# Two-layer transformer forward pass with window and top-k attention, gated MLP

A Trainium2 kernel in Tile, and a series of changes to it. Each change is traced through the code, then its result is given.

The kernel normalizes 512 tokens of width 1024 and runs two layers of projections, rotary embedding, window attention with sinks (kind "a"), indexed top-k attention (kind "b"), an output projection, a gated MLP and a gated side input. Most matmuls split each operand into a high and a low `F32R` part and add the cross products in PSUM; ScalarE makes most of the high parts, and VectorE or GpSimd subtracts to make the low ones. Most weights are streamed through the pools `wst` and `wsp` by `w_pump`, most activation tiles live in 28 `slots` and 12 `tmp` tiles, and all PSUM tiles share eight banks under one tag. Python generators driven by `Order` interleave projections, scores, values and top-k in code order, with `later` postponing transposes. Dependencies tracked on the tiles order the engines.

## The inputs

The reference program's inputs, by name, type and shape:

~~~text
x: float32 [1, 512, 1024]
p: float32 [2, 1, 512, 256]
positions: int32 [1, 512]
ln_in_g: float32 [1024]
ln_in_b: float32 [1024]
w_in: float32 [2, 1024, 1704]
attn_sinks: float32 [2, 8]
idx_k_g: float32 [2, 32]
idx_k_b: float32 [2, 32]
w_o: float32 [2, 1024, 1024]
ln1_g: float32 [2, 1024]
ln1_b: float32 [2, 1024]
w_gu: float32 [2, 1024, 5632]
w_down: float32 [2, 2816, 1024]
w_pg: float32 [2, 1024, 1024]
w_pp: float32 [2, 256, 1024]
ln2_g: float32 [2, 1024]
ln2_b: float32 [2, 1024]
~~~

## The kernel

This version passes the check below.

~~~python
import math
from contextlib import ExitStack
import numpy as np
import concourse.bass as bass
import concourse.tile as tile
from concourse import mybir
from concourse._compat import with_exitstack
F32 = mybir.dt.float32
F32R = mybir.dt.float32r
I32 = mybir.dt.int32
AF = mybir.ActivationFunctionType
OP = mybir.AluOpType
L = 2
S = 512
D = 1024
NT = S // 128
KT = D // 128
HD = 64
NH = 8
IH = 8
ID = 32
TOPK = 128
FF = 2816
PD = 256
EPS = 1e-5
ALPHA = (2 * L) ** 0.25
NEG = -1e30
TAKEN = -3e38
THETA = 10000.0
QA, KA, QB, KB, QI, NIN = 0, 512, 768, 1280, 1408, 1704
NSLOT, NTMP = 28, 12
D_GI, D_K, D_Q, AHEAD = 9.0, 8.0, 10.0, 2
IDX_PACE, NSTART, R_MAIN, R_TOP = 1.5, 2, 0.75, 0.001
LAG, FILL = dict(a=1, b=2), {2: 6, 5: -2}
QS = [("a", 0), ("a", 1), ("b", 0), ("b", 1)]
class Order:
    def __init__(self):
        self.now = 0.0
        self.held = []
    def later(self, delay, fn):
        self.held.append((self.now + delay, fn))
    def tick(self, cost):
        self.now += cost
        while self.held and self.held[0][0] <= self.now:
            self.held.pop(0)[1]()
    def flush(self):
        while self.held:
            self.held.pop(0)[1]()
    def run(self, *streams):
        live = [[0.0, n, g, r] for n, (g, r) in enumerate(streams)]
        while live:
            live.sort(key=lambda e: e[:2])
            for e in live:
                try:
                    c = next(e[2])
                except StopIteration:
                    live.remove(e)
                    break
                if c is not None:
                    c, pace = c if isinstance(c, tuple) else (c, c)
                    e[0] += pace / e[3]
                    self.tick(c)
                    break
            else:
                assert self.held, "every stream waits"
                self.held.pop(0)[1]()
@with_exitstack
def hybrid_kernel(ctx: ExitStack, tc: tile.TileContext, x, p, positions, ln_in_g, ln_in_b, w_in,
                  attn_sinks, idx_k_g, idx_k_b, w_o, ln1_g, ln1_b, w_gu, w_down, w_pg, w_pp,
                  ln2_g, ln2_b, inv_freq, out):
    nc = tc.nc
    PE, V, A, G, SP = nc.tensor, nc.vector, nc.scalar, nc.gpsimd, nc.sync
    const = ctx.enter_context(tc.tile_pool(name="const", bufs=1))
    wst = ctx.enter_context(tc.tile_pool(name="wst", bufs=3))
    wsp = ctx.enter_context(tc.tile_pool(name="wsp", bufs=5))
    slots = ctx.enter_context(tc.tile_pool(name="slots", bufs=NSLOT))
    tmp = ctx.enter_context(tc.tile_pool(name="tmp", bufs=NTMP))
    small = ctx.enter_context(tc.tile_pool(name="small", bufs=4))
    psum = ctx.enter_context(tc.tile_pool(name="psum", bufs=1, space=bass.MemoryType.PSUM))
    order = Order()
    def bank(tag, bufs, dt=F32):
        return psum.tile([128, 512], dt, name="bank", tag="bank", bufs=8)
    def acc():
        return bank("acc", 4)
    def slot(dt=F32R):
        return slots.tile([128, 512], dt, name="slot", tag="slot")
    def t2k(dt=F32):
        return tmp.tile([128, 512], dt, name="t2k", tag="t2k")
    def sm(n, name):
        return small.tile([128, n], F32, name=name, tag=name)
    def bcast_row(dst, src_ap, off, n):
        return SP.dma_start(dst, bass.AP(tensor=src_ap.tensor, offset=src_ap.offset + off, ap=[[0, 128], [1, n]]))
    posi = const.tile([128, NT], I32, name="posi")
    invf = const.tile([128, 48], F32, name="invf")
    posf = const.tile([128, NT], F32, name="posf")
    sink = const.tile([128, L, NH], F32, name="sink")
    nsink = const.tile([128, L, NH], F32, name="nsink")
    ikg = const.tile([128, L, ID], F32, name="ikg")
    ikb = const.tile([128, L, ID], F32, name="ikb")
    fh = const.tile([128, KT, S], F32R, name="fh")
    fl = const.tile([128, KT, S], F32R, name="fl")
    xt = []
    for t in range(NT):
        xt.append(const.tile([128, D], F32, name=f"x{t}"))
    idf = const.tile([128, 128], F32, name="idf")
    idr = const.tile([128, 128], F32R, name="idr")
    def load_x(t):
        for c in (slice(0, 512), slice(512, D)) if t == 0 else (slice(0, D),):
            SP.dma_start(xt[t][:, c], x[0, t * 128:(t + 1) * 128, c])
    gb4 = t2k()
    for i, row in enumerate((ln_in_g, ln_in_b)):
        SP.dma_start(gb4[2 * i:2 * i + 2], bass.AP(tensor=row.tensor, offset=row.offset, ap=[[512, 2], [1, 512]]))
    load_x(0)
    A.dma_start(posi, bass.AP(tensor=positions.tensor, offset=positions.offset, ap=[[1, 128], [128, NT]]))
    A.dma_start(invf, bass.AP(tensor=inv_freq.tensor, offset=inv_freq.offset, ap=[[0, 128], [1, 48]]))
    gb = {}
    def load_gb(key, g_ap, b_ap, off):
        g_t = const.tile([128, D], F32, name="lng", tag="lng")
        b_t = const.tile([128, D], F32, name="lnb", tag="lnb")
        for dst, src in ((g_t, g_ap), (b_t, b_ap)):
            tc.keep_in_program_order(bcast_row(dst, src, off, D))
        gb[key] = (g_t, b_t)
    wq = []
    def plan(a, *cols, extra=False):
        wq.append((a, cols, extra))
    def rows(w, k, a, c0, c1):
        return w[k * 128:(k + a) * 128, c0:c1]
    def plan_down(w, f):
        wq.append(("raw", w, f))
        for name in ("11", "t1", "21", "t2", "22", "t3", "t4"):
            wq.append(("op", name, name == "t4"))
    GROUPS = ((0, 1), (2, 3), (4, 5), (6, 7), (8, 9), (10,))
    for l in range(L):
        for k, a in ((0, 3), (3, 3), (6, 2)):
            plan(a, rows(w_in[l], k, a, QI, NIN))
        for k in range(0, KT, 2):
            plan(2, rows(w_in[l], k, 2, KA, KA + 256), rows(w_in[l], k, 2, KB, KB + 128))
        for c in (QA, QA + 256, QB, QB + 256):
            for k in range(0, KT, 4):
                plan(4, rows(w_in[l], k, 4, c, c + 256))
        for k0 in (0, 4):
            for h in range(2):
                for k in range(k0, k0 + 4, 2):
                    plan(2, rows(w_o[l], k, 2, h * 512, (h + 1) * 512))
        for fs in GROUPS:
            for f in fs:
                for c in (f * 256, FF + f * 256):
                    for k in range(0, KT, 4):
                        plan(4, rows(w_gu[l], k, 4, c, c + 256))
            if len(fs) == 2:
                plan_down(w_down[l], fs[0])
            else:
                for h in range(2):
                    plan(2, rows(w_down[l], 2 * fs[0], 2, h * 512, (h + 1) * 512))
        for h in range(2):
            for k in range(0, KT, 2):
                plan(2, rows(w_pg[l], k, 2, h * 512, (h + 1) * 512), extra=h == 1)
            plan(2, rows(w_pp[l], 0, 2, h * 512, (h + 1) * 512), extra=h == 1)
    wst_live, w_live = {}, {}
    W_AHEAD, ST_AHEAD = 5, 3
    X_AT = {1: 1, 3: 2, 4: 3}
    wpos = dict(dma=0, split=0, use=0, room=W_AHEAD)
    quarter = {}
    def w_dma(i):
        if wq[i][0] == "op":
            return
        if wq[i][0] == "raw":
            _, w, f = wq[i]
            for q in ("11", "12", "21", "22"):
                h = int(q[1]) - 1
                quarter[q] = [slot(F32) for _ in range(2)]
                for j in range(2):
                    r = (2 * (f + j) + int(q[0]) - 1) * 128
                    SP.dma_start(quarter[q][j], w[r:r + 128, h * 512:(h + 1) * 512])
            return
        a, cols, _ = wq[i]
        n = sum(ap.shape[1] for ap in cols)
        st = wst.tile([128, 1024], F32, name="wst", tag="wst")
        sv = st[:, :a * n].rearrange("p (a n) -> p a n", a=a)
        o = 0
        for ap in cols:
            SP.dma_start(sv[:, :, o:o + ap.shape[1]], ap.rearrange("(a p) n -> p a n", p=128))
            o += ap.shape[1]
        wst_live[i] = st
        if i in X_AT:
            load_x(X_AT[i])
    def w_split(i):
        if wq[i][0] == "raw":
            return
        if wq[i][0] == "op":
            src = quarter[wq[i][1]]
            wpos["room"] -= 1
            w = wsp.tile([128, 2, 1024], F32R, name="wsp", tag="wsp")
            w = w.rearrange("p s (a n) -> p s a n", a=2)
            for j in range(2):
                A.copy(w[:, 0, j], src[j])
                G.tensor_tensor(w[:, 1, j], src[j], w[:, 0, j], OP.subtract)
            if wq[i][1] == "11":
                quarter["t4"] = src
            if wq[i][1] == "t1":
                with tc.issue_after(quarter["after"]):
                    for t4, b, t2 in zip(quarter["t4"], quarter["21"], quarter["t2"]):
                        V.tensor_tensor(t4, b, t2, OP.subtract)
            w_live[i] = [[w[:, r, j] for j in range(2)] for r in range(2)]
            return
        a, cols, extra = wq[i]
        n = sum(ap.shape[1] for ap in cols)
        st = wst_live.pop(i)
        if extra:
            w = [[slot()[:, :n] for _ in range(a)] for _ in range(2)]
            for k in range(a):
                A.copy(w[0][k], st[:, k * n:(k + 1) * n])
                V.tensor_tensor(w[1][k], st[:, k * n:(k + 1) * n], w[0][k], OP.subtract)
            w_live[i] = w
        else:
            wpos["room"] -= 1
            w = wsp.tile([128, 2, 1024], F32R, name="wsp", tag="wsp")
            A.copy(w[:, 0, :a * n], st[:, :a * n])
            G.tensor_tensor(w[:, 1, :a * n], st[:, :a * n], w[:, 0, :a * n], OP.subtract)
            w = w[:, :, :a * n].rearrange("p s (a n) -> p s a n", a=a)
            w_live[i] = [[w[:, r, k] for k in range(a)] for r in range(2)]
    def w_sums(after):
        q = quarter
        q["after"] = after
        q["t1"], q["t2"] = ([t2k() for _ in range(2)] for _ in range(2))
        with tc.issue_after(after):
            for j in range(2):
                V.tensor_tensor(q["t1"][j], q["12"][j], q["11"][j], OP.subtract)
                V.tensor_tensor(q["t2"][j], q["22"][j], q["t1"][j], OP.subtract)
                V.tensor_tensor(q["12"][j], q["22"][j], q["12"][j], OP.subtract)
        q["t3"] = q["12"]
    def w_pump():
        while True:
            go = False
            staged = sum(e[0] != "op" for e in wq[wpos["split"]:wpos["dma"]])
            if wpos["dma"] < len(wq) and staged < ST_AHEAD:
                w_dma(wpos["dma"])
                wpos["dma"] += 1
                go = True
            i = wpos["split"]
            if i < wpos["dma"] and (wpos["room"] or wq[i][0] == "raw" or wq[i][2] is True and wq[i][0] != "op"):
                w_split(i)
                wpos["split"] += 1
                go = True
            if not go:
                return
    def w_take():
        i = wpos["use"]
        if wq[i][0] == "raw":
            i += 1
        wpos["use"] = i + 1
        assert i in w_live, (i, wpos)
        return w_live.pop(i)
    def w_rel():
        wpos["room"] += 1
        w_pump()
    def mm3(o, sh, sl, mh, ml, start, stop, again=False):
        PE.matmul(o, sh, mh, start=start, stop=False, skip_group_check=again)
        PE.matmul(o, sh, ml, start=False, stop=False, skip_group_check=again)
        PE.matmul(o, sl, mh, start=False, stop=stop, skip_group_check=again)
    jp = const.tile([128, 128], I32, name="jp")
    G.iota(jp, pattern=[[1, 128]], base=0, channel_multiplier=-1)
    V.tensor_scalar(idf, jp, 0.0, None, op0=OP.is_equal)
    V.tensor_copy(idr, idf)
    causal = const.tile([128, S], F32, name="causal")
    G.memset(causal[:, :S - 128], 0.0)
    V.tensor_scalar(causal[:, S - 128:], jp, 0.0, NEG, op0=OP.is_gt, op1=OP.mult)
    win = const.tile([128, 256], F32, name="win")
    V.tensor_scalar(win[:, :128], jp, 0.0, NEG, op0=OP.is_le, op1=OP.mult)
    V.tensor_copy(win[:, 128:], causal[:, S - 128:])
    gb_in = []
    for i in range(4):
        ps = bank("gb", 4)
        PE.matmul(ps, idf[:4, i, None].to_broadcast([4, 128]), gb4[:4], start=True, stop=True)
        gb_in.append(ps)
    def tok(t):
        return slice(t * 128, (t + 1) * 128)
    def rstd_of(var, n=1, more=None):
        v = sm(n, f"lnv{n}")
        s = sm(n, f"lns{n}")
        t = sm(n, f"lnt{n}")
        d = 1 if more is None else D
        if more is None:
            V.tensor_scalar(v, var, EPS, None, op0=OP.add)
        else:
            V.tensor_scalar(v, var, more, D * EPS, op0=OP.add, op1=OP.add)
        V.tensor_scalar(s.bitcast(I32), v.bitcast(I32), -0.5, float(0x5F3759DF + (math.frexp(d)[1] - 1) * 2 ** 22),
                        op0=OP.mult, op1=OP.add)
        V.tensor_scalar(v, v, -0.5 / d, None, op0=OP.mult)
        for _ in range(3):
            for i in range(n):
                c = slice(i, i + 1)
                V.tensor_scalar(t[:, c], s[:, c], s[:, c], v[:, c], op0=OP.mult, op1=OP.mult)
                V.tensor_scalar(s[:, c], t[:, c], 1.5, s[:, c], op0=OP.add, op1=OP.mult)
        return s
    stats = {}
    def ln_stats(t, h):
        if h == 0:
            stats[t] = small.tile([128, 2, 6], F32, name="bst", tag="bst")
        V.bn_stats(stats[t][:, h, :], xt[t][:, h * 512:(h + 1) * 512])
    def ln_in(t):
        mv = sm(2, "bmv")
        for h in range(2):
            ln_stats(t, h)
        V.bn_aggr(mv, stats.pop(t))
        halves = [xt[t][:, h * 512:(h + 1) * 512] for h in range(2)]
        for h, c in enumerate(halves):
            V.scalar_tensor_tensor(c, c, mv[:, 0:1], gb_in[h], op0=OP.subtract, op1=OP.mult)
        rs = rstd_of(mv[:, 1:2])
        for h, c in enumerate(halves):
            V.scalar_tensor_tensor(c, c, rs, gb_in[2 + h], op0=OP.mult, op1=OP.add)
    def ln_apply(t, key):
        g_t, b_t = gb[key]
        mv = sm(2, "bmv")
        V.bn_aggr(mv, stats.pop(t))
        lo, hi = slice(0, 512), slice(512, D)
        G.tensor_scalar(xt[t][:, hi], xt[t][:, hi], mv[:, 0:1], None, op0=OP.subtract)
        G.tensor_tensor(xt[t][:, hi], xt[t][:, hi], g_t[:, hi], OP.mult)
        V.scalar_tensor_tensor(xt[t][:, lo], xt[t][:, lo], mv[:, 0:1], g_t[:, lo], op0=OP.subtract, op1=OP.mult)
        rs = rstd_of(mv[:, 1:2])
        for c in (lo, hi):
            V.scalar_tensor_tensor(xt[t][:, c], xt[t][:, c], rs, b_t[:, c], op0=OP.mult, op1=OP.add)
            SP.dma_start(out[0, t * 128:(t + 1) * 128, c], xt[t][:, c])
    def ln_sums(t, sums, key):
        g_t, b_t = gb[key]
        nm, var = sm(1, "lnm"), sm(2, "lnvar")
        V.tensor_scalar(nm, sums[:, 0:1], sums[:, 1:2], -1.0 / D, op0=OP.add, op1=OP.mult)
        for h in range(2):
            A.activation(t2k(), xt[t][:, h * 512:(h + 1) * 512], AF.Square, bias=nm, accum_out=var[:, h:h + 1])
        V.scalar_tensor_tensor(xt[t], xt[t], nm, g_t, op0=OP.add, op1=OP.mult)
        rs = rstd_of(var[:, 0:1], more=var[:, 1:2])
        V.scalar_tensor_tensor(xt[t], xt[t], rs, b_t, op0=OP.mult, op1=OP.add)
    def to_features(t):
        ts = slice(t * 128, (t + 1) * 128)
        for j in range(KT // 4):
            ps = bank("tp", 2)
            for i in range(4):
                k = 4 * j + i
                PE.transpose(ps[:, i * 128:(i + 1) * 128], xt[t][:, k * 128:(k + 1) * 128], idf)
            pv = ps.rearrange("p (a n) -> p a n", a=4)
            A.copy(fh[:, 4 * j:4 * j + 4, ts], pv)
            V.tensor_tensor(fl[:, 4 * j:4 * j + 4, ts], pv, fh[:, 4 * j:4 * j + 4, ts], OP.subtract)
    G.tensor_copy(posf, posi)
    tab64 = const.tile([128, NT, 2, 64], F32, name="tab64")
    tab32 = const.tile([128, NT, 2, 32], F32, name="tab32")
    def split_bits(v, bits):
        e = math.floor(math.log2(abs(v)))
        q = 2.0 ** (e - bits + 1)
        return math.floor(v / q) * q
    def rotary():
        n = NT * 48
        ang, kk, aa, pr = t2k(), t2k(), t2k(), t2k()
        a3 = ang[:, :n].rearrange("p (t f) -> p t f", t=NT)
        G.tensor_tensor(a3, posf[:, :, None].to_broadcast([128, NT, 48]),
                        invf[:, None, :].to_broadcast([128, NT, 48]), OP.mult)
        magic = 1.5 * 2.0 ** 23
        for period, bits, terms in ((2 * math.pi * 4096, 7, 6), (2 * math.pi, 11, 4)):
            G.tensor_scalar(kk[:, :n], ang[:, :n], 1.0 / period, magic, op0=OP.mult, op1=OP.add)
            G.tensor_scalar(kk[:, :n], kk[:, :n], magic, None, op0=OP.subtract)
            rest = period
            for i in range(terms):
                c = split_bits(rest, bits) if i < terms - 1 else float(np.float32(rest))
                rest -= c
                G.tensor_scalar(pr[:, :n], kk[:, :n], -c, None, op0=OP.mult)
                G.tensor_tensor(ang[:, :n], pr[:, :n], ang[:, :n], OP.add)
        lim = 3.1415925
        G.tensor_scalar(ang[:, :n], ang[:, :n], lim, -lim, op0=OP.min, op1=OP.max)
        A.activation(aa[:, :n], ang[:, :n], AF.Sin)
        A.activation(kk[:, :n], ang[:, :n], AF.Sin, scale=0.5)
        G.tensor_tensor(kk[:, :n], kk[:, :n], kk[:, :n], OP.mult)
        G.tensor_scalar(kk[:, :n], kk[:, :n], -2.0, 1.0, op0=OP.mult, op1=OP.add)
        s3 = aa[:, :n].rearrange("p (t f) -> p t f", t=NT)
        c3 = kk[:, :n].rearrange("p (t f) -> p t f", t=NT)
        for tab, f0, h in ((tab64, 0, 32), (tab32, 32, 16)):
            A.copy(tab[:, :, 0, :h], c3[:, :, f0:f0 + h])
            A.copy(tab[:, :, 0, h:], c3[:, :, f0:f0 + h])
            A.copy(tab[:, :, 1, :h], s3[:, :, f0:f0 + h])
            G.tensor_scalar(tab[:, :, 1, h:], s3[:, :, f0:f0 + h], -1.0, None, op0=OP.mult)
    w_pump()
    ln_in(0)
    rotary()
    bcast_row(ikg.rearrange("p a b -> p (a b)"), idx_k_g, 0, L * ID)
    bcast_row(ikb.rearrange("p a b -> p (a b)"), idx_k_b, 0, L * ID)
    bcast_row(sink.rearrange("p a b -> p (a b)"), attn_sinks, 0, L * NH)
    V.tensor_scalar(nsink, sink, -1.0, None, op0=OP.mult)
    def rope(src, t, n, d, hi, lo, dup, each=False, top=None):
        h = d // 2
        tab = tab64 if d == 64 else tab32
        tab = tab[:, t:t + n] if each else tab[:, t, None].to_broadcast([128, n, 2, d])
        t12 = t2k()[:, :2 * n * d].rearrange("p (n c d) -> p n c d", n=n, c=2)
        V.tensor_tensor(t12, src[:, :, None].to_broadcast([128, n, 2, d]), tab, OP.mult)
        t1, t2 = t12[:, :, 0], t12[:, :, 1]
        G.tensor_tensor(t1.rearrange("p n (u i) -> p n u i", u=2), t1.rearrange("p n (u i) -> p n u i", u=2),
                        t2.rearrange("p n (u i) -> p n u i", u=2)[:, :, ::-1], OP.add)
        s = t1 if dup == 1 else t1[:, :, None, :].to_broadcast([128, n, dup, d])
        (top or A.copy)(hi, s)
        G.tensor_tensor(lo, s, hi, OP.subtract)
    def turn(dst, src, n):
        ps = bank("tp", 2, F32R)
        for i in range(n):
            PE.transpose(ps[:, i * 128:(i + 1) * 128], src[:, i * 128:(i + 1) * 128], idr)
        A.copy(dst, ps[:, :n * 128])
    ALL = ((0, 1), (2, 3))
    TAIL = ((0,), (1,), (2,), (3,))
    def from_f(t, k):
        return fh[:, k, tok(t)], fl[:, k, tok(t)]
    def take(n):
        return [w_take() for _ in range(n)]
    def project(ws, n, blocks, lhs, done, rel=0):
        ks = [(i, r, len(w[0])) for i, w in enumerate(ws) for r in range(len(w[0]))]
        ps = [acc() for _ in blocks]
        for k, (i, r, a) in enumerate(ks):
            for o, t in zip(ps, blocks):
                mm3(o[:, :n], *lhs(t, k), ws[i][0][r], ws[i][1][r], k == 0, k == len(ks) - 1)
            if i < rel and r == a - 1:
                w_rel()
            yield 3 * len(blocks) * 0.218 * n / 512
        for o, t in zip(ps, blocks):
            done(t, o)
    for l in range(L):
        kT = {(c, s): slot() for c in range(3) for s in range(2)}
        kiT = slot()
        qiT, qT, work, wi, vt, vb, ma = {}, {}, {}, {}, {}, {}, {}
        ready = set()
        kin, kmv = {}, {}
        def gi_out(t, ps):
            u = t % 2
            if u == 0:
                kin[t] = sm(2 * ID, "kin").rearrange("p (u d) -> p u d", u=2)
                kmv[t] = sm(4, "kmv").rearrange("p (u d) -> p u d", u=2)
            st = sm(6, "kst6")
            V.tensor_copy(kin[t - u][:, u], ps[:, 256:288])
            V.bn_stats(st, ps[:, 256:288])
            V.bn_aggr(kmv[t - u][:, u], st)
            qs = []
            if t > 0:
                wi[t] = small.tile([128, IH], F32, name="wi", tag="wi", bufs=4)
                V.tensor_scalar(wi[t], ps[:, 288:296], IH ** -0.5 * ID ** -0.5, None, op0=OP.mult)
                qs = [slot(), slot()]
                r1 = ps[:, :256].rearrange("p (n d) -> p n d", n=IH)
                for j in range(2):
                    qv = qs[j].rearrange("p (n u s d) -> p n u s d", n=4, u=2, s=2)
                    rope(r1[:, 4 * j:4 * j + 4], t, 4, ID, qv[:, :, :, 0], qv[:, :, :, 1], 2, top=G.tensor_copy)
            if u == 1:
                t0 = t - 1
                kn, mv = kin[t0], kmv[t0]
                rs = rstd_of(mv[:, :, 1], 2)
                for i in range(2):
                    V.scalar_tensor_tensor(kn[:, i], kn[:, i], mv[:, i, 0:1], ikg[:, l], op0=OP.subtract, op1=OP.mult)
                    V.scalar_tensor_tensor(kn[:, i], kn[:, i], rs[:, i:i + 1], ikb[:, l], op0=OP.mult, op1=OP.add)
                ks = slot()
                iv = ks[:, :256].rearrange("p (t s u d) -> p t s u d", t=2, s=2, u=2)
                rope(kn, t0, 2, ID, iv[:, :, 0], iv[:, :, 1], 2, each=True, top=G.tensor_copy)
            def turns():
                if u == 1:
                    turn(kiT[:, t0 * 128:(t + 1) * 128], ks, 2)
                    ready.add(("ki", t0))
                for j, q in enumerate(qs):
                    qiT[t, j] = slot()
                    turn(qiT[t, j], q, 4)
                ready.add(("i", t))
                order.tick(0.6)
            order.later(D_GI, turns)
        def kv_out(t, ps):
            vt[t] = slot(F32)
            G.memset(vt[t][:, :320], 0.0)
            vb[t] = slot()
            G.memset(vb[t][:, :320].bitcast(F32), 0.0)
            kss = []
            for c0, n, o in ((0, 2, 0), (2, 1, 256)):
                ks = slot()
                kv = ks[:, :n * 256].rearrange("p (n s u d) -> p n s u d", n=n, s=2, u=2)
                rope(ps[:, o:o + n * 64].rearrange("p (n d) -> p n d", n=n), t, n, HD, kv[:, :, 0], kv[:, :, 1], 2)
                for i in range(n):
                    v = o + (n + i) * 64
                    if c0 + i < 2:
                        A.copy(vt[t][:, 64 + 128 * (c0 + i):128 * (c0 + i + 1)], ps[:, v:v + 64])
                    else:
                        A.copy(vb[t][:, 64:128], ps[:, v:v + 64])
                        V.tensor_tensor(vb[t][:, 192:256], ps[:, v:v + 64], vb[t][:, 64:128], OP.subtract)
                kss.append((c0, n, ks))
            def turns():
                for c0, n, ks in kss:
                    pt = bank("tp", 2, F32R)
                    for i in range(2 * n):
                        PE.transpose(pt[:, i * 128:(i + 1) * 128], ks[:, i * 128:(i + 1) * 128], idr)
                    for i in range(2 * n):
                        A.copy(kT[c0 + i // 2, i % 2][:, tok(t)], pt[:, i * 128:(i + 1) * 128])
                ready.add(("k", t))
                order.tick(0.4)
            order.later(D_K, turns)
        def q_out(kind, g):
            def f(t, ps):
                qs = slot()
                qv = qs.rearrange("p (n s d) -> p n s d", n=4, s=2)
                rope(ps[:, :256].rearrange("p (n d) -> p n d", n=4), t, 4, HD, qv[:, :, 0], qv[:, :, 1], 1)
                def turns():
                    qo = slot()
                    turn(qo, qs, 4)
                    qT[kind, t, g] = qo
                    ready.add((kind, t, g))
                    order.tick(0.3)
                order.later(D_Q, turns)
            return f
        def wait(*keys):
            while not all(k in ready for k in keys):
                yield None
        def index():
            for t in range(1, NT):
                yield from wait(("i", t), *[("ki", b) for b in range(0, t + 1, 2)])
                nk = (t + 1) * 128
                work[t] = const.tile([128, nk], F32, name=f"work{t}", tag=f"work{t}")
                for h in range(IH):
                    ps = bank("sc", 2)
                    PE.matmul(ps[:, :nk], qiT[t, h // 4][:, (h % 4) * 128:(h % 4 + 1) * 128], kiT[:, :nk],
                              start=True, stop=True)
                    A.activation(ps[:, :nk], ps[:, :nk], AF.Relu)
                    V.scalar_tensor_tensor(work[t], ps[:, :nk], wi[t][:, h:h + 1],
                                           causal[:, S - nk:] if h == 0 else work[t], op0=OP.mult, op1=OP.add)
                    yield 0.22 * nk / 512, IDX_PACE
                ready.add(("w", t))
        def topk():
            for t in range(1, NT):
                yield from wait(("w", t))
                w = work[t]
                for _ in range(TOPK // 8):
                    m8 = sm(8, "m8")
                    V.max(m8, w)
                    V.match_replace(w, m8, w, TAKEN)
                    yield 1e-3
                V.tensor_scalar(w, w, TAKEN / 2, NEG, op0=OP.is_gt, op1=OP.mult)
                ready.add(("s", t))
        def scores(kind, t, g, st):
            if kind == "a":
                k0, nk, c = max(0, t - 1) * 128, (256 if t else 128), g
                mask = win if t else win[:, 128:]
                yield from wait((kind, t, g), *[("k", b) for b in range(max(2, t + 1))])
            else:
                k0, nk, c = 0, (t + 1) * 128, 2
                yield from wait((kind, t, g), *[("k", b) for b in range(max(2, t + 1))], *[("s", t)] * (t > 0))
                mask = work[t] if t else causal[:, S - 128:]
            nn = max(nk, 256)
            per = 512 // nn
            ng, sums = sm(4, "ng"), sm(4, "sums")
            es = []
            for j in range(4):
                if j % per == 0:
                    ps, e = bank("sc", 2), t2k()
                o = j % per * nn
                for s in range(2):
                    PE.matmul(ps[:, o:o + nn], qT[kind, t, g][:, j * 128:(j + 1) * 128], kT[c, s][:, k0:k0 + nn],
                              start=(s == 0), stop=(s == 1))
                es.append(e[:, o:o + nk])
                far = nsink[:, l, 4 * g + j:4 * g + j + 1] if kind == "a" else 3e38
                V.tensor_tensor_reduce(es[j], ps[:, o:o + nk], mask, -HD ** -0.5, far, op0=OP.add, op1=OP.min,
                                       accum_out=ng[:, j:j + 1])
                yield 0.44 * nn / 512
            for j in range(4):
                A.activation(es[j], es[j], AF.Exp, bias=ng[:, j:j + 1], scale=-1.0, accum_out=sums[:, j:j + 1])
            if kind == "a":
                ek = sm(4, "ek")
                G.tensor_tensor(ek, sink[:, l, 4 * g:4 * g + 4], ng, OP.add)
                A.activation(ek, ek, AF.Exp)
                G.tensor_tensor(sums, sums, ek, OP.add)
            V.reciprocal(sums, sums)
            rb = small.tile([128, 256], F32, name="rb", tag="rb", bufs=3)
            G.tensor_copy(rb.rearrange("p (j d) -> p j d", j=4), sums[:, :, None].to_broadcast([128, 4, 64]))
            st.extend([es, rb, k0 // 128, nk // 128])
        def values(kind, t, g, st):
            es, rb, b0, nb = st
            c = g if kind == "a" else 2
            o = acc()[:, :256].rearrange("p (a n) -> p a n", a=2)
            pts = {}
            lag, cost = LAG[kind], (0.65 if kind == "b" else 0.87)
            if kind == "b":
                yield from wait("x read")
            def pv(b):
                for u in range(2):
                    if kind == "b":
                        h, lo = vb[b0 + b][:, 64 - 64 * u:192 - 64 * u], vb[b0 + b][:, 192 - 64 * u:320 - 64 * u]
                        mm3(o, h, lo, pts[b][0][:, u], pts[b][1][:, u], b == 0 and u == 0, b == nb - 1 and u == 1)
                        continue
                    f = 64 + 128 * c - 64 * u
                    PE.matmul(o, vt[b0 + b][:, f:f + 128], pts[b][:, u], start=b == 0 and u == 0,
                              stop=b == nb - 1 and u == 1)
            for b in range(nb):
                ps = bank("tp", 2)
                for j in range(4):
                    PE.transpose(ps[:, j * 128:(j + 1) * 128], es[j][:, b * 128:(b + 1) * 128], idf)
                if kind == "b":
                    pp = [t2k(F32R) for _ in range(2)]
                    A.copy(pp[0], ps)
                    V.tensor_tensor(pp[1], ps, pp[0], OP.subtract)
                    pts[b] = [pt.rearrange("p (a u n) -> p u a n", a=2, u=2) for pt in pp]
                else:
                    pt = t2k()
                    A.copy(pt, ps)
                    pts[b] = pt.rearrange("p (a u n) -> p u a n", a=2, u=2)
                yield 0.44
                if b >= lag:
                    pv(b - lag)
                    yield cost
            pr = bank("tp", 2)
            for a in range(2):
                PE.transpose(pr[:, a * 128:(a + 1) * 128], rb[:, a * 128:(a + 1) * 128], idf)
            tt = t2k()
            rr, of = (tt[:, i * 256:(i + 1) * 256].rearrange("p (a n) -> p a n", a=2) for i in range(2))
            A.copy(rr, pr[:, :256].rearrange("p (a n) -> p a n", a=2))
            yield 0.44
            for b in range(max(0, nb - lag), nb):
                pv(b)
                yield cost
            V.tensor_tensor(of, o, rr, OP.mult)
            if kind == "a":
                m = ma[t, g] = slot().rearrange("p (s a n) -> p s a n", s=2, a=2)
                hi, lo = m[:, 0], m[:, 1]
            else:
                k = 4 + 2 * g
                hi, lo = fh[:, k:k + 2, tok(t)], fl[:, k:k + 2, tok(t)]
            A.copy(hi, of)
            G.tensor_tensor(lo, of, hi, OP.subtract)
            ready.add(("m" + kind, t, g))
        units = [("a", t, g) for g in range(2) for t in range(NT)] + [("b", t, g) for t in range(NT) for g in range(2)]
        def attention():
            st = {}
            for i in range(len(units) + AHEAD):
                gs = []
                if i in FILL:
                    yield 0.0, FILL[i]
                if i < len(units):
                    st[i] = []
                    gs.append(scores(*units[i], st[i]))
                if i >= AHEAD:
                    gs.append(values(*units[i - AHEAD], st.pop(i - AHEAD)))
                while gs:
                    none = True
                    for g in list(gs):
                        try:
                            c = next(g)
                        except StopIteration:
                            gs.remove(g)
                            none = False
                            continue
                        if c is not None:
                            none = False
                            yield c
                    if none:
                        yield None
        def res_out(h, scale, norm=None, stat=False):
            c = slice(h * 512, (h + 1) * 512)
            def f(t, ps):
                if stat:
                    if h == 0:
                        stats[t] = sm(2, "lnsum")
                    V.tensor_tensor_reduce(xt[t][:, c], ps, xt[t][:, c], 1.0, 0.0, op0=OP.add, op1=OP.add,
                                           accum_out=stats[t][:, h:h + 1])
                elif scale is None:
                    V.tensor_tensor(xt[t][:, c], ps, xt[t][:, c], OP.add)
                else:
                    V.scalar_tensor_tensor(xt[t][:, c], xt[t][:, c], scale, ps, op0=OP.mult, op1=OP.add)
                if norm is not None:
                    ln_sums(t, stats.pop(t), norm)
            return f
        def from_ma(t, k):
            m = ma[t, k // 2]
            return m[:, 0, k % 2], m[:, 1, k % 2]
        def queries(kind, g):
            ws = take(2)
            for b in ALL:
                yield from project(ws, 256, b, from_f, q_out(kind, g), 2 * (b is ALL[-1]))
        def start():
            ws = take(3)
            for t in range(NT):
                if l == 0 or t == 3:
                    to_features(t)
                    yield 0.9
                if l == 0 and t + 1 < NT:
                    ln_in(t + 1)
                yield from project(ws, 296, (t,), from_f, gi_out, 3 * (t == 3))
            ws = take(4)
            for b in ALL:
                yield from project(ws, 384, b, from_f, kv_out, 4 * (b is ALL[-1]))
            for q in QS[:NSTART]:
                yield from queries(*q)
        def rest():
            for q in QS[NSTART:]:
                yield from queries(*q)
            ready.add("x read")
            yield from wait(*[("ma", t, g) for t in range(NT) for g in range(2)])
            for h in range(2):
                ws = take(2)
                for b in ALL:
                    yield from project(ws, 512, b, from_ma, res_out(h, ALPHA), 2 * (b is ALL[-1]))
        order.run((start(), 1.0), (index(), 1.0))
        load_gb(("1", l), ln1_g, ln1_b, l * D)
        order.run((rest(), R_MAIN), (attention(), 1.0), (topk(), R_TOP))
        order.flush()
        wo = [take(2), take(2)]
        def last_o():
            for b in TAIL:
                for h in range(2):
                    yield from project(wo[h], 512, b, lambda t, k: from_f(t, k + 4),
                                       res_out(h, None, ("1", l) if h == 1 else None, True), 2 * (b is TAIL[-1]))
        order.run((last_o(), 1.0))
        load_gb(("2", l), ln2_g, ln2_b, l * D)
        def gate_up(first, made):
            ps = {}
            ws = take(4)
            def product(j, f, k, r):
                wh, wl = (ws[2 * j + k // 4][s][k % 4][:, f * 128:(f + 1) * 128] for s in range(2))
                mm3(ps[j, f][:, r], wh, wl, fh[:, k, r], fl[:, k, r], k == 0, k == KT - 1)
            def finish(f):
                a = t2k()
                A.activation(a, ps[0, f], AF.Silu)
                V.tensor_tensor(a, ps[1, f], a, OP.mult)
                made(f, a)
            if first:
                to_features(0)
                to_features(1)
                for j in range(2):
                    ps[j, 0], ps[j, 1] = acc(), acc()
                    for k in range(KT):
                        for f in range(2):
                            product(j, f, k, slice(0, 256))
                    to_features(2 + j)
            r = slice(256, 512) if first else slice(0, 512)
            for f in range(2):
                if (0, f) not in ps:
                    ps[0, f] = acc()
            for k in range(KT):
                for f in range(2):
                    product(0, f, k, r)
                if k % 4 == 3:
                    w_rel()
            for f in range(2):
                if (1, f) not in ps:
                    ps[1, f] = acc()
                for k in range(KT):
                    product(1, f, k, r)
                    if f == 1 and k % 4 == 3:
                        w_rel()
                finish(f)
        def parts(src, pair=None):
            h = pair or [slot()[:, :src.shape[1]] for _ in range(2)]
            A.copy(h[0], src)
            end = V.tensor_tensor(h[1], src, h[0], OP.subtract)
            return h, end.ins
        def factors(r):
            lo, hi = slice(0, 256), slice(256, 512)
            def made(f, a):
                r[f] = a
                if f == 0:
                    a11 = slot()
                    r["11"], _ = parts(a[:, lo], [a11[:, lo], a11[:, hi]])
                    r["q"] = t2k()
                    V.tensor_tensor(r["q"][:, lo], a[:, lo], a[:, hi], OP.subtract)
                    return
                e, o = r.pop(0), r.pop(1)
                q1, q2 = t2k(), r.pop("q")
                s12 = [slot(), slot()]
                V.tensor_tensor(q1[:, lo], e[:, hi], o[:, hi], OP.add)
                r["s1"], _ = parts(q1[:, lo], [p[:, lo] for p in s12])
                odd, _ = parts(o)
                V.tensor_tensor(q1[:, hi], q1[:, lo], e[:, lo], OP.subtract)
                r["s2"], _ = parts(q1[:, hi], [p[:, hi] for p in s12])
                V.tensor_tensor(q2[:, hi], o[:, lo], q1[:, hi], OP.subtract)
                s34, r["end"] = parts(q2)
                for name, src, c in (("12", odd, lo), ("22", odd, hi), ("s3", s34, lo), ("s4", s34, hi)):
                    r[name] = [p[:, c] for p in src]
            return made
        def down(hs, first):
            seen = set()
            def add(half, h, ps):
                for u in range(2):
                    t = 2 * half + u
                    res_out(h, ALPHA if first and (t, h) not in seen else None)(t, ps[u])
                    seen.add((t, h))
            def product(left, w, ps, fs, new, stop):
                for u in range(2):
                    c = slice(u * 128, (u + 1) * 128)
                    for f in fs:
                        sh, sl = hs[f][left]
                        mm3(ps[u], sh[:, c], sl[:, c], w[0][f], w[1][f], new and f == 0, stop and f == 1, True)
            pa, pc, pb = ([acc(), acc()] for _ in range(3))
            three = tuple(zip(("11", "s1", "12"), take(3), (pa, pc, pb), ((0, 0), (1, 1), (0, 0))))
            for f in range(2):
                for left, w, ps, out in three:
                    product(left, w, ps, (f,), True, True)
                    if f == 1:
                        w_rel()
                        add(*out, ps)
            for left, ps, out in (("s2", pa, (0, 1)), ("s4", pc, (0, 1)), ("s3", pa, (1, 1)), ("22", pa, (1, 0))):
                w = w_take()
                product(left, w, ps, (0, 1), False, True)
                w_rel()
                add(*out, ps)
        for gi, fs in enumerate(GROUPS):
            hs = []
            for f in fs:
                if len(fs) == 2:
                    hs.append({})
                    gate_up(f == 0, factors(hs[-1]))
                    if f == fs[0]:
                        w_sums(hs[0]["end"])
                else:
                    gate_up(False, lambda f, a: hs.append(parts(a)[0]))
                if gi == 1 and f == fs[0]:
                    pT = {}
                    for k in range(2):
                        ps = bank("tp", 2)
                        for t in range(NT):
                            o = t % 2 * 256 + k * 128
                            PE.transpose(ps[:, tok(t)], pin[t // 2][:, o:o + 128], idf)
                        pT[k] = [slot(), slot()]
                        A.copy(pT[k][0], ps)
                        V.tensor_tensor(pT[k][1], ps, pT[k][0], OP.subtract)
            if gi == 0:
                pin = [slot(F32), slot(F32)]
                for i in range(2):
                    SP.dma_start(pin[i].rearrange("p (t n) -> p t n", t=2),
                                 p[l, 0, i * 256:(i + 1) * 256].rearrange("(t p) n -> p t n", p=128))
            if len(fs) == 2:
                down(hs, gi == 0)
                continue
            for h in range(2):
                ps = [acc() for _ in range(NT)]
                n = len(hs)
                for j in range(n):
                    if j % 2 == 0:
                        w = w_take()
                    for t in range(NT):
                        mm3(ps[t], hs[j][0][:, tok(t)], hs[j][1][:, tok(t)], w[0][j % 2], w[1][j % 2],
                            j == 0, j == n - 1)
                    if j % 2 == 1:
                        w_rel()
                for t in range(NT):
                    res_out(h, None)(t, ps[t])
        wg = [take(5) if h == 0 else None for h in range(2)]
        for b in TAIL:
            for h in range(2):
                if wg[h] is None:
                    wg[h] = take(5)
                ws = wg[h]
                c = slice(h * 512, (h + 1) * 512)
                ps = [acc() for _ in b]
                pq = [bank("sc", 2) for _ in b]
                for k in range(KT):
                    w = ws[k // 2]
                    for i, t in enumerate(b):
                        mm3(ps[i], *from_f(t, k), w[0][k % 2], w[1][k % 2], k == 0, k == KT - 1)
                    if b is TAIL[-1] and h == 0 and k % 2 == 1:
                        w_rel()
                for k in range(2):
                    w = ws[4]
                    for i, t in enumerate(b):
                        mm3(pq[i], pT[k][0][:, tok(t)], pT[k][1][:, tok(t)], w[0][k], w[1][k], k == 0, k == 1)
                if b is TAIL[-1] and h == 0:
                    w_rel()
                for i, t in enumerate(b):
                    a = t2k()
                    A.activation(a, ps[i], AF.Sigmoid)
                    V.tensor_tensor(a, pq[i], a, OP.mult)
                    if l == L - 1:
                        V.tensor_tensor(xt[t][:, c], xt[t][:, c], a, OP.add)
                        ln_stats(t, h)
                        if h == 1:
                            ln_apply(t, ("2", l))
                    else:
                        if h == 0:
                            stats[t] = sm(2, "lnsum")
                        V.tensor_tensor_reduce(xt[t][:, c], xt[t][:, c], a, 1.0, 0.0, op0=OP.add, op1=OP.add,
                                               accum_out=stats[t][:, h:h + 1])
                        if h == 1:
                            ln_sums(t, stats.pop(t), ("2", l))
            if l < L - 1 and b == (2,):
                to_features(0)
                to_features(1)
        if l < L - 1:
            to_features(2)
_INS = ["x", "p", "positions", "ln_in_g", "ln_in_b", "w_in", "attn_sinks", "idx_k_g", "idx_k_b", "w_o",
        "ln1_g", "ln1_b", "w_gu", "w_down", "w_pg", "w_pp", "ln2_g", "ln2_b"]
def kernel(**inputs):
    import concourse.bacc as _bacc
    from concourse.bass_utils import run_bass_kernel_spmd as _run
    nc = _bacc.Bacc("TRN2", target_bir_lowering=False, num_devices=1)
    arrays, args = {}, []
    ins = [(n, np.ascontiguousarray(np.asarray(inputs[n]))) for n in _INS]
    inv = np.concatenate([THETA ** -(np.arange(h, dtype=np.float32) / np.float32(h)).astype(np.float64)
                          for h in (HD // 2, ID // 2)]).astype(np.float32)
    for name, a in ins + [("inv_freq", inv)]:
        arrays[f"in_{name}_dram"] = a
        args.append(nc.dram_tensor(f"in_{name}_dram", a.shape, mybir.dt.from_np(a.dtype), kind="ExternalInput").ap())
    o = nc.dram_tensor("out_0_dram", (1, S, D), F32, kind="ExternalOutput").ap()
    with tile.TileContext(nc, schedule_with_timeline_sim=True) as tc:
        hybrid_kernel(tc, *args, o)
    r = _run(nc, [arrays], core_ids=[0])
    return r.results[0]["out_0_dram"]
~~~

## The check

Each version is built for the chip and then run in the instruction-level simulator with its race detector on. The run must end, and the outputs must be finite and agree with the reference within bounds. A version can fail by a data race (a PSUM bank conflict among them), a semaphore race, a deadlock, NaN or inf, wrong values, a read of memory that it has not written, or a refusal by the build. The simulator fills memory that was never written with NaN and refuses most reads of bytes that still belong to an earlier tile. Tile gives a tile its slot at its first write; tiles of one tag take their slots in the order in which the code first writes them, while other ready work may be reordered; a deadlock over slots is found when the kernel is built.

## Change 1, to the kernel above

~~~diff
--- before.py
+++ after.py
@@ -29,7 +29,7 @@
 THETA = 10000.0
 QA, KA, QB, KB, QI, NIN = 0, 512, 768, 1280, 1408, 1704
 NSLOT, NTMP = 28, 12
-D_GI, D_K, D_Q, AHEAD = 9.0, 8.0, 10.0, 2
+D_GI, D_K, D_Q, D_LOW, AHEAD = 9.0, 8.0, 10.0, 1.5, 2
 IDX_PACE, NSTART, R_MAIN, R_TOP = 1.5, 2, 0.75, 0.001
 LAG, FILL = dict(a=1, b=2), {2: 6, 5: -2}
 QS = [("a", 0), ("a", 1), ("b", 0), ("b", 1)]
@@ -37,8 +37,8 @@
     def __init__(self):
         self.now = 0.0
         self.held = []
-    def later(self, delay, fn):
-        self.held.append((self.now + delay, fn))
+    def later(self, delay, fn, soon=False):
+        self.held.insert(0 if soon else len(self.held), (self.now + delay, fn))
     def tick(self, cost):
         self.now += cost
         while self.held and self.held[0][0] <= self.now:
@@ -262,6 +262,9 @@
     G.iota(jp, pattern=[[1, 128]], base=0, channel_multiplier=-1)
     V.tensor_scalar(idf, jp, 0.0, None, op0=OP.is_equal)
     V.tensor_copy(idr, idf)
+    swap = const.tile([128, 128], F32R, name="swap")
+    V.tensor_copy(swap[:, :64], idf[:, 64:])
+    V.tensor_copy(swap[:, 64:], idf[:, :64])
     causal = const.tile([128, S], F32, name="causal")
     G.memset(causal[:, :S - 128], 0.0)
     V.tensor_scalar(causal[:, S - 128:], jp, 0.0, NEG, op0=OP.is_gt, op1=OP.mult)
@@ -471,13 +474,13 @@
                 ks = slot()
                 kv = ks[:, :n * 256].rearrange("p (n s u d) -> p n s u d", n=n, s=2, u=2)
                 rope(ps[:, o:o + n * 64].rearrange("p (n d) -> p n d", n=n), t, n, HD, kv[:, :, 0], kv[:, :, 1], 2)
+                vs = slot()[:, :n * 192].rearrange("p (n d) -> p n d", n=n)
+                pv = ps[:, o + n * 64:o + n * 128].rearrange("p (n d) -> p n d", n=n)
                 for i in range(n):
-                    v = o + (n + i) * 64
-                    if c0 + i < 2:
-                        A.copy(vt[t][:, 64 + 128 * (c0 + i):128 * (c0 + i + 1)], ps[:, v:v + 64])
-                    else:
-                        A.copy(vb[t][:, 64:128], ps[:, v:v + 64])
-                        V.tensor_tensor(vb[t][:, 192:256], ps[:, v:v + 64], vb[t][:, 64:128], OP.subtract)
+                    top = vs[:, i].rearrange("p (s d) -> p s d", s=3)[:, ::2]
+                    A.copy(top, pv[:, i, None].to_broadcast([128, 2, 64]))
+                    vt[t, c0 + i] = vs[:, i]
+                V.tensor_tensor(vs[:, :, 64:128], pv, vs[:, :, :64], OP.subtract)
                 kss.append((c0, n, ks))
             def turns():
                 for c0, n, ks in kss:
@@ -569,33 +572,26 @@
         def values(kind, t, g, st):
             es, rb, b0, nb = st
             c = g if kind == "a" else 2
-            o = acc()[:, :256].rearrange("p (a n) -> p a n", a=2)
+            bk = acc()
+            o2 = bk.rearrange("p (u n) -> p u n", u=2)
             pts = {}
-            lag, cost = LAG[kind], (0.65 if kind == "b" else 0.87)
+            lag, cost = LAG[kind], 0.48
             if kind == "b":
                 yield from wait("x read")
             def pv(b):
                 for u in range(2):
-                    if kind == "b":
-                        h, lo = vb[b0 + b][:, 64 - 64 * u:192 - 64 * u], vb[b0 + b][:, 192 - 64 * u:320 - 64 * u]
-                        mm3(o, h, lo, pts[b][0][:, u], pts[b][1][:, u], b == 0 and u == 0, b == nb - 1 and u == 1)
-                        continue
-                    f = 64 + 128 * c - 64 * u
-                    PE.matmul(o, vt[b0 + b][:, f:f + 128], pts[b][:, u], start=b == 0 and u == 0,
-                              stop=b == nb - 1 and u == 1)
+                    for s in range(2):
+                        PE.matmul(o2[:, u], vt[b0 + b, c][:, 64 * u:64 * u + 128], pts[b][s][:, u],
+                                  start=b == 0 and u == 0 and s == 0, stop=b == nb - 1 and u == 1 and s == 1,
+                                  skip_group_check=True)
             for b in range(nb):
                 ps = bank("tp", 2)
                 for j in range(4):
                     PE.transpose(ps[:, j * 128:(j + 1) * 128], es[j][:, b * 128:(b + 1) * 128], idf)
-                if kind == "b":
-                    pp = [t2k(F32R) for _ in range(2)]
-                    A.copy(pp[0], ps)
-                    V.tensor_tensor(pp[1], ps, pp[0], OP.subtract)
-                    pts[b] = [pt.rearrange("p (a u n) -> p u a n", a=2, u=2) for pt in pp]
-                else:
-                    pt = t2k()
-                    A.copy(pt, ps)
-                    pts[b] = pt.rearrange("p (a u n) -> p u a n", a=2, u=2)
+                pp = [t2k(F32R) for _ in range(2)]
+                A.copy(pp[0], ps)
+                V.tensor_tensor(pp[1], ps, pp[0], OP.subtract)
+                pts[b] = [pt.rearrange("p (a u n) -> p u a n", a=2, u=2) for pt in pp]
                 yield 0.44
                 if b >= lag:
                     pv(b - lag)
@@ -610,7 +606,15 @@
             for b in range(max(0, nb - lag), nb):
                 pv(b)
                 yield cost
-            V.tensor_tensor(of, o, rr, OP.mult)
+            low = t2k(F32R)
+            A.copy(low, bk)
+            yield 0.0
+            order.later(D_LOW, lambda: merge(kind, t, g, bk, low, rr, of), True)
+        def merge(kind, t, g, bk, low, rr, of):
+            PE.matmul(bk, swap, low, start=False, stop=True, skip_group_check=True)
+            for u in range(2):
+                r = slice(64 * u, 64 * u + 64)
+                V.tensor_tensor(of[r], bk[r, 256 * u:256 * u + 256].rearrange("p (a n) -> p a n", a=2), rr[r], OP.mult)
             if kind == "a":
                 m = ma[t, g] = slot().rearrange("p (s a n) -> p s a n", s=2, a=2)
                 hi, lo = m[:, 0], m[:, 1]
~~~

The change packs V into high, low and high columns in `vs`, splits the probabilities for both kinds, and adds the low half through `swap` in a delayed `merge`. Two things are to be checked: whether the `start` flags in `pv` and `merge` make every column of `bk` accumulate only its own products, and whether `bk`, `low` and `tt` can stay held until `merge` without blocking their pools.

`pv` sends u = 0 to columns 0:256 of `bk` and u = 1 to 256:512, with 128 stationary columns each, so all 128 partitions. Only the first matmul has `start`; by the Trainium skill's PSUM page it clears the written-bits of the whole bank in every quadrant written. The first u = 1 product overwrites, and the rest add. `merge` uses `start=False` with all 512 columns set, and `swap` moves each row of `low` by 64. Rows 0:64 of u = 0 and 64:128 of u = 1 get high plus low; only these enter `of`.

A kind "a" unit has two `e` tiles. In code order five of them, two `pp`, one rope tile and a waiting `low` and `tt` make 10 of 12 `tmp` slots. Two projection banks, a score bank, a transpose bank and two `bk` make 6 of 8.

In kind "b" units reach four `e` tiles, but there `merge` takes no slot: it works on placed tiles and writes `fh`, `fl`. A first write waiting for `bk`, `low` or `tt` waits for nothing behind itself, and `order.flush()` precedes `last_o`.

Verdict: it passes the check.

Result: the version passed the check.

## Change 2, to the kernel above

~~~diff
--- before.py
+++ after.py
@@ -349,20 +349,25 @@
         return math.floor(v / q) * q
     def rotary():
         n = NT * 48
-        ang, kk, aa, pr = t2k(), t2k(), t2k(), t2k()
+        ang, kk, aa = t2k(), t2k(), t2k()
         a3 = ang[:, :n].rearrange("p (t f) -> p t f", t=NT)
         G.tensor_tensor(a3, posf[:, :, None].to_broadcast([128, NT, 48]),
                         invf[:, None, :].to_broadcast([128, NT, 48]), OP.mult)
         magic = 1.5 * 2.0 ** 23
         for period, bits, terms in ((2 * math.pi * 4096, 7, 6), (2 * math.pi, 11, 4)):
             G.tensor_scalar(kk[:, :n], ang[:, :n], 1.0 / period, magic, op0=OP.mult, op1=OP.add)
-            G.tensor_scalar(kk[:, :n], kk[:, :n], magic, None, op0=OP.subtract)
+            G.tensor_scalar(kk[:, :n], kk[:, :n], magic, 1.0, op0=OP.subtract, op1=OP.mult)
             rest = period
+            products = []
             for i in range(terms):
                 c = split_bits(rest, bits) if i < terms - 1 else float(np.float32(rest))
                 rest -= c
-                G.tensor_scalar(pr[:, :n], kk[:, :n], -c, None, op0=OP.mult)
-                G.tensor_tensor(ang[:, :n], pr[:, :n], ang[:, :n], OP.add)
+                if i % 2 == 0:
+                    pr = t2k()
+                products.append(pr[:, i % 2 * n:i % 2 * n + n])
+                A.mul(products[-1], kk[:, :n], -c)
+            for pr in products:
+                G.tensor_tensor(ang[:, :n], pr, ang[:, :n], OP.add)
         lim = 3.1415925
         G.tensor_scalar(ang[:, :n], ang[:, :n], lim, -lim, op0=OP.min, op1=OP.max)
         A.activation(aa[:, :n], ang[:, :n], AF.Sin)
@@ -375,7 +380,7 @@
             A.copy(tab[:, :, 0, :h], c3[:, :, f0:f0 + h])
             A.copy(tab[:, :, 0, h:], c3[:, :, f0:f0 + h])
             A.copy(tab[:, :, 1, :h], s3[:, :, f0:f0 + h])
-            G.tensor_scalar(tab[:, :, 1, h:], s3[:, :, f0:f0 + h], -1.0, None, op0=OP.mult)
+            G.tensor_scalar(tab[:, :, 1, h:], s3[:, :, f0:f0 + h], -1.0, 1.0, op0=OP.mult, op1=OP.mult)
     w_pump()
     ln_in(0)
     rotary()
~~~

In `rotary`, the products of `kk` and the parts of each period move to `A.mul`, two per `pr` tile, and are added to `ang` afterwards; two single-operation `tensor_scalar` calls gain a multiplication by 1.0. Two things are to be checked: whether the `tmp` slots suffice for all `pr` tiles of a period alongside `ang`, `kk` and `aa`, and whether `A.mul` gives products precise enough for the range reduction.

With `n = NT * 48` = 192, two products fill 384 of a tile's 512 columns. Six terms make three `pr` tiles and four terms make two. The tag `t2k` has been written only by `gb4` before `rotary`, because `ln_in(0)` works in `xt` and `small`. With `ang`, `kk` and `aa` the sum is 1 + 3 + 5 = 9 tiles, so the 12 slots hold all of them even if none is released. Each period begins at i = 0 with a fresh `pr`, so the rebinding in `for pr in products` overwrites nothing.

`kk` holds an integer while the products are formed. Positions are int32 and the largest frequency is 1, so |`kk`| stays below 2^17 for the first period, and near 2^11 for the second. The parts of the periods before the last have 7 and 11 bits, so those products fit fp32's 24 bits. ScalarE computes in fp32, by the Trainium skill's ScalarE page, so these are exact and the last is rounded once. `ang` receives them in term order, and a factor of 1.0 changes no value.

Verdict: it passes the check.

Result: the version passed the check.

## Change 3, on top of change 1

~~~diff
--- before.py
+++ after.py
@@ -423,7 +423,7 @@
     for l in range(L):
         kT = {(c, s): slot() for c in range(3) for s in range(2)}
         kiT = slot()
-        qiT, qT, work, wi, vt, vb, ma = {}, {}, {}, {}, {}, {}, {}
+        qiT, qT, work, wi, vt, ma = {}, {}, {}, {}, {}, {}
         ready = set()
         kin, kmv = {}, {}
         def gi_out(t, ps):
@@ -465,10 +465,6 @@
                 order.tick(0.6)
             order.later(D_GI, turns)
         def kv_out(t, ps):
-            vt[t] = slot(F32)
-            G.memset(vt[t][:, :320], 0.0)
-            vb[t] = slot()
-            G.memset(vb[t][:, :320].bitcast(F32), 0.0)
             kss = []
             for c0, n, o in ((0, 2, 0), (2, 1, 256)):
                 ks = slot()
~~~

The change removes the `vb` dictionary and, in `kv_out`, the allocation and zeroing of `vt[t]` and `vb[t]`. Two things are to be checked: whether every column of `vs` that `pv` reads through `vt[b0 + b, c]` is written by `kv_out` itself, and whether nothing still reads `vb` or the entries `vt[t]` keyed by `t` alone.

`kv_out` views each head's part of `vs` as 192 columns. `top` takes pieces 0 and 2 of three, so `A.copy(top, ...)` writes columns 0:64 and 128:192, and the `V.tensor_tensor` into `vs[:, :, 64:128]` writes the rest. `pv` reads `64 * u:64 * u + 128` for u = 0 and 1, that is 0:128 and 64:192. Each column read has a writer among these two instructions, and zeroed padding has no part in the products.

The reads in `values` use the pair `vt[b0 + b, c]` with c in 0, 1, 2. The loop over `((0, 2, 0), (2, 1, 256))` stores pairs 0 and 1 from the first pass and 2 from the second, for each of four blocks: 12 entries, all stored in `start()` before `attention()` begins. The tiles under the plain key `t` and in `vb` were written by memsets alone, so eight short-lived tiles a layer leave the 28 `slots`. The assignment binds six names to six dictionaries, and `vt` remains among them.

Verdict: it passes the check.

Result: the version passed the check.

## Change 4, to the kernel above

This one passes the check and is taken as given; later changes start from it.

~~~diff
--- before.py
+++ after.py
@@ -356,8 +356,9 @@
         magic = 1.5 * 2.0 ** 23
         for period, bits, terms in ((2 * math.pi * 4096, 7, 6), (2 * math.pi, 11, 4)):
             G.tensor_scalar(kk[:, :n], ang[:, :n], 1.0 / period, magic, op0=OP.mult, op1=OP.add)
-            G.tensor_scalar(kk[:, :n], kk[:, :n], magic, None, op0=OP.subtract)
+            G.tensor_scalar(kk[:, :n], kk[:, :n], magic, 1.0, op0=OP.subtract, op1=OP.mult)
             rest = period
+            products = []
             for i in range(terms):
                 c = split_bits(rest, bits) if i < terms - 1 else float(np.float32(rest))
                 rest -= c
~~~

## Change 5, on top of change 4

~~~diff
--- before.py
+++ after.py
@@ -349,7 +349,7 @@
         return math.floor(v / q) * q
     def rotary():
         n = NT * 48
-        ang, kk, aa, pr = t2k(), t2k(), t2k(), t2k()
+        ang, kk, aa = t2k(), t2k(), t2k()
         a3 = ang[:, :n].rearrange("p (t f) -> p t f", t=NT)
         G.tensor_tensor(a3, posf[:, :, None].to_broadcast([128, NT, 48]),
                         invf[:, None, :].to_broadcast([128, NT, 48]), OP.mult)
@@ -362,8 +362,7 @@
             for i in range(terms):
                 c = split_bits(rest, bits) if i < terms - 1 else float(np.float32(rest))
                 rest -= c
-                G.tensor_scalar(pr[:, :n], kk[:, :n], -c, None, op0=OP.mult)
-                G.tensor_tensor(ang[:, :n], pr[:, :n], ang[:, :n], OP.add)
+                G.scalar_tensor_tensor(ang[:, :n], kk[:, :n], -c, ang[:, :n], op0=OP.mult, op1=OP.add)
         lim = 3.1415925
         G.tensor_scalar(ang[:, :n], ang[:, :n], lim, -lim, op0=OP.min, op1=OP.max)
         A.activation(aa[:, :n], ang[:, :n], AF.Sin)
~~~

The change drops the `pr` tile from `rotary` and replaces each multiply and add pair with one `G.scalar_tensor_tensor` that updates `ang` in place. Two things are to be checked: whether the build accepts `scalar_tensor_tensor` on the GpSimd engine with these operands, and whether the fused form computes `kk` times `-c` plus `ang` with the precision the range reduction needs.

`G` is `nc.gpsimd`. The new line hands it `scalar_tensor_tensor` with two tensor inputs, `kk` and `ang`, one scalar `-c`, and the operations mult and add. Elsewhere in the kernel this instruction is always issued on `V`, as in `ln_in`, `ln_sums` and `index`, while `G` runs `tensor_scalar`, `tensor_tensor`, `tensor_copy`, `memset` and `iota`. The instruction is one of the Vector engine's; GpSimd has no form of it, whatever the operands. `rotary()` is called after `ln_in(0)` and before the layer loop, so the first call met is the one for the period 2 * pi * 4096 at i = 0. The build refuses the program there, and nothing is simulated.

The arithmetic is no second fault. The leading parts of the two periods have 7 and 11 bits and `kk` is a small integer, so their products are exact in fp32 and the fused sum equals multiply followed by add. Dropping `pr` leaves three `tmp` tiles in `rotary`. The engine alone decides.

Verdict: the build refuses it.

Result: the version was refused by the build.

~~~text
ValueError: I-184: Engine Pool is invalid for TensorScalarPtr instruction. Must be DVE. A scalar_tensor_tensor runs only on the Vector engine (DVE), and the compiler refuses the program. Use nc.vector.scalar_tensor_tensor
  line 895, in kernel: hybrid_kernel(tc, *args, o)
  line 381, in hybrid_kernel: rotary()
  line 365, in rotary: G.scalar_tensor_tensor(ang[:, :n], kk[:, :n], -c, ang[:, :n], op0=OP.mult, op1=OP.add)
~~~
